# A change to a kernel

A Trainium2 kernel in Tile for eight cores. Each change is traced through the code before it is run; then its result is given, and at the end why.

## The inputs

From the reference program:

~~~python
D_MODEL = 1024
BATCH = 1
SEQ = 1024
DEPTH = 1
CHUNK = 64
N_META = 16
Q_BLOCK = 128
C_CONV = D_MODEL // 2
CONV_K = 31
N_HEADS = D_MODEL // 128
QK_NOPE = 64
QK_ROPE = 32
V_DIM = 64
Q_LORA = 3 * D_MODEL // 8
KV_LORA = D_MODEL // 4
ROPE_THETA = 10000.0
D_ATTN = N_HEADS * V_DIM
D_MIX = C_CONV + D_ATTN
N_IN = 2 * C_CONV + Q_LORA + KV_LORA + QK_ROPE
N_GROUPS = 4
EXPERTS_PER_GROUP = 8
N_EXPERTS = N_GROUPS * EXPERTS_PER_GROUP
TOP_K = 2
D_EXPERT = D_MODEL // 4
MOE_BLOCK = 128
DEEPNORM_ALPHA = (2.0 * DEPTH) ** 0.25
DEEPNORM_BETA = (8.0 * DEPTH) ** -0.25
EPS = 1e-5
NEG_INF = -1e30
kernel_name = 'hybrid_conv_mla_hmoe_deepnorm'
~~~

The reference program's inputs, by name, type and shape, before any split over the cores:

~~~text
x: bfloat16 [1, 1024, 1024]
meta_tokens: bfloat16 [16, 1024]
ln_in_g: bfloat16 [1024]
ln_in_b: bfloat16 [1024]
w_in: bfloat16 [1, 1024, 1696]
conv_w: bfloat16 [1, 31, 512]
conv_b: bfloat16 [1, 512]
conv_ln_g: bfloat16 [1, 512]
conv_ln_b: bfloat16 [1, 512]
q_norm_g: bfloat16 [1, 384]
w_uq: bfloat16 [1, 384, 768]
kv_norm_g: bfloat16 [1, 256]
w_ukv: bfloat16 [1, 256, 1024]
conv_out_g: bfloat16 [1, 512]
attn_out_g: bfloat16 [1, 512]
w_o: bfloat16 [1, 1024, 1024]
ln1_g: bfloat16 [1, 1024]
ln1_b: bfloat16 [1, 1024]
w_rg: bfloat16 [1, 1024, 4]
b_rg: bfloat16 [1, 4]
w_re: bfloat16 [1, 1024, 32]
b_re: bfloat16 [1, 32]
w_gate: bfloat16 [1, 32, 1024, 256]
w_up: bfloat16 [1, 32, 1024, 256]
w_down: bfloat16 [1, 32, 256, 1024]
ln2_g: bfloat16 [1, 1024]
ln2_b: bfloat16 [1, 1024]
~~~

## The kernel

This version passes the check below. Parts that the changes do not touch are left out, as marked.

~~~python
from contextlib import ExitStack
import ml_dtypes
import numpy as np
import concourse.bass as bass
from concourse import mybir
BF = mybir.dt.bfloat16
F32 = mybir.dt.float32
I32 = mybir.dt.int32
U32 = mybir.dt.uint32
ALU = mybir.AluOpType
ACTF = mybir.ActivationFunctionType
AX = mybir.AxisListType
G8 = [list(range(8))]
D = 1024
# ... lines 15 to 22 left out
def _tables():
    half = 16
    inv = 10000.0 ** (-np.arange(half, dtype=np.float64) / half)
    ang = np.arange(1040, dtype=np.float64)[:, None] * inv[None, :]
    c, s = np.cos(ang), np.sin(ang)
    rope = np.concatenate([c, c, -s, s], axis=1).astype(ml_dtypes.bfloat16)
    core = np.zeros((8, 8), np.float32)
# ... lines 30 to 33 left out
            core[p, 4 + g] = p + 8 * g
    eye = np.eye(128)
    tri = (np.arange(128)[:, None] < np.arange(128)[None, :]).astype(np.float64)
    ones = np.ones((128, 128))
    slots = np.tile(np.arange(128)[None, :], (128, 1))
    tok = np.zeros((128, 8, 4))
# ... lines 40 to 46 stand in the diff
    V, S, P, T, SP = nc.vector, nc.scalar, nc.gpsimd, nc.tensor, nc.sync
    rope_np, core_np, consts_np = _tables()
    rope_d = nc.inline_tensor(rope_np, "rope_tab")
    core_d = nc.inline_tensor(core_np, "core_tab")
    consts_d = nc.inline_tensor(consts_np, "const_tab")
    pid = nc.partition_id()
    with ExitStack() as ctx:
        sb = ctx.enter_context(tc.sbuf_pool(name="sb", bufs=1))
        ps = ctx.enter_context(tc.psum_pool(name="ps", bufs=8))
        dr = ctx.enter_context(tc.tile_pool(name="dr", bufs=1, space=bass.MemoryType.DRAM))
# ... lines 57 to 67 stand in the diff
        def small(n=1, dt=F32, p=128):
            cnt[0] += 1
            return sb.tile([p, n], dt, name=f"sm{cnt[0]}")
        def gate(inst, after):
            tc.add_manual_dep(inst.ins, after.ins.name, SYNC, reason="load window")
        xA = et([128, D], BF, "xA")
# ... lines 74 to 86 stand in the diff
        voff = {}
# ... lines 88 to 152 stand in the diff
        S.preload_act_table_set("natural_log_exp_and_others")
        def rsq(var, p=128, ecol=0, n=1):
            r = small(n, p=p)
            l = small(n, p=p)
            S.activation(l[:], var, ACTF.Ln, bias=epst[0:p, ecol:ecol + 1])
            S.activation(r[:], l[:], ACTF.Exp, scale=-0.5)
            return r
        def rsq_newton(var, eps=EPS):
            v = small()
            V.tensor_scalar(out=v[:], in0=var, scalar1=eps, scalar2=None, op0=ALU.add)
# ... lines 163 to 165 left out
            V.tensor_scalar(out=y[:].bitcast(I32), in0=sh[:], scalar1=-1.0, scalar2=float(0x5F3759DF), op0=ALU.mult, op1=ALU.add)
            nh = small()
            V.tensor_scalar(out=nh[:], in0=v[:], scalar1=-0.5, scalar2=None, op0=ALU.mult)
            for _ in range(3):
# ... lines 170 to 172 left out
                V.tensor_scalar(out=y2[:], in0=a[:], scalar1=1.5, scalar2=y[:], op0=ALU.add, op1=ALU.mult)
                y = y2
            return y
        def stats(src, p, n, stt=None):
# ... lines 177 to 183 left out
        vT = st([128, 45], F32, "vT")
# ... lines 185 to 187 left out
        def vcol(nm, k):
            return vT[:, voff[nm] + k:voff[nm] + k + 1]
        xnB = et([16, D], BF, "xnB")
        xnA = et([128, D], BF, "xnA")
        mv = stats(xA, 128, D)
        r = rsq(mv[:, 1:2])
        V.tensor_scalar(out=xnA[:], in0=xA[:], scalar1=mv[:, 0:1], scalar2=r[:], op0=ALU.subtract, op1=ALU.mult)
        mv = stats(xB, 16, D)
        r = rsq(mv[:, 1:2], p=16)
        V.tensor_scalar(out=xnB[:], in0=xB[:], scalar1=mv[:, 0:1], scalar2=r[:], op0=ALU.subtract, op1=ALU.mult)
        wj = bank()
        for _ in range(9):
            T.matmul(wj[:], ident, consts[:, 0:512], start=True, stop=True)
        hT = et([128, 8, 144], BF, "hT")
        hbanks = [bank(BF), bank(BF)]
        for hb in range(2):
            bv = hbanks[hb][:, 0:576].rearrange("p (k n) -> p k n", k=4)
            for kk in range(4):
                k = kk * 2 + hb
                T.transpose(bv[:, kk, 0:128], xnA[:, k * 128:(k + 1) * 128], ident)
                T.transpose(bv[:, kk, 128:144], xnB[:, k * 128:(k + 1) * 128], ident[0:16, 0:16])
        for kk in range(4):
            for hb in range(2):
                bv = hbanks[hb][:, 0:576].rearrange("p (k n) -> p k n", k=4)
                k = kk * 2 + hb
                if hb == 0:
                    V.tensor_scalar(out=hT[:, k, :], in0=bv[:, kk, :], scalar1=vcol("ln_in_g", k), scalar2=vcol("ln_in_b", k),
# ... lines 215 to 239 stand in the diff
        for k in range(8):
            T.matmul(zr[:, 0:32], hT[:, k, 0:128], wqkv[:, k, 640:672], start=(k == 0), stop=(k == 7))
        for k in range(8):
            T.matmul(zr[0:16, 32:64], hT[:, k, 128:144], wqkv[:, k, 640:672], start=(k == 0), stop=(k == 7))
        for j in range(3):
            T.matmul(zr[:, 64:65], sq[:, j * 128:(j + 1) * 128], ones[:, 0:1], start=(j == 0), stop=(j == 2))
        for j in range(2):
            T.matmul(zr[:, 65:66], sqk[:, j, 0:128], ones[:, 0:1], start=(j == 0), stop=(j == 1))
        for j in range(2):
            T.matmul(zr[0:16, 66:67], sqk[:, j, 128:144], ones[:, 0:1], start=(j == 0), stop=(j == 1))
# ... lines 250 to 257 left out
        P.memset(vtok[:], 1.0)
        P.memset(vm[:], 1.0)
        S.activation(qtok[:, 8, 64:96], zr[:, 0:32], ACTF.Copy)
        S.activation(krm[:], zr[0:16, 32:64], ACTF.Copy)
        for hb in range(2):
            b = bank()
            for j in range(3):
                T.matmul(b[:, 0:384], cT[:, j, :], wuq[:, j, hb * 384:(hb + 1) * 384], start=(j == 0), stop=(j == 2))
            src = b[:, 0:384].rearrange("p (h d) -> p h d", h=4)
# ... lines 267 to 272 left out
        V.tensor_tensor(out=ra[:], in0=qtok[:, :, 64:96], in1=rope_t[:, 0:32].unsqueeze(1).broadcast_to([128, 9, 32]), op=ALU.mult)
        V.tensor_tensor(out=rb[:, :, 0:16], in0=qtok[:, :, 80:96], in1=rope_t[:, 32:48].unsqueeze(1).broadcast_to([128, 9, 16]), op=ALU.mult)
        V.tensor_tensor(out=rb[:, :, 16:32], in0=qtok[:, :, 64:80], in1=rope_t[:, 48:64].unsqueeze(1).broadcast_to([128, 9, 16]), op=ALU.mult)
        V.tensor_tensor(out=qtok[:, :, 64:96], in0=ra[:], in1=rb[:], op=ALU.add)
        P.tensor_copy(ktok[:, :, 64:96], qtok[:, 8:9, 64:96].broadcast_to([128, 8, 32]))
        for hb in range(2):
            b = bank()
            for j in range(2):
                T.matmul(b[:], ckT[:, j, 0:128], wukv[:, j, hb * 512:(hb + 1) * 512], start=(j == 0), stop=(j == 1))
            src = b[:].rearrange("p (h d) -> p h d", h=4)
            if hb == 0:
                S.activation(ktok[:, 0:4, 0:64], src[:, :, 0:64], ACTF.Copy, scale=rqk[:, 1:2])
                S.activation(vtok[:, 0:4, 0:64], src[:, :, 64:128], ACTF.Copy, scale=rqk[:, 1:2])
            else:
                V.tensor_scalar(out=ktok[:, 4:8, 0:64], in0=src[:, :, 0:64], scalar1=rqk[:, 1:2], scalar2=None, op0=ALU.mult)
                V.tensor_scalar(out=vtok[:, 4:8, 0:64], in0=src[:, :, 64:128], scalar1=rqk[:, 1:2], scalar2=None, op0=ALU.mult)
        qkT = et([96, 8, 256], BF, "qkT")
        for w, tk in ((0, qtok), (1, ktok)):
            b = bank(BF)
            bv = b[0:96, :].rearrange("p (h n) -> p h n", h=8)
            for h in range(8):
                T.transpose(bv[:, h, :], tk[:, h, :], ident)
            if w == 0:
                S.activation(qkT[:, :, 0:128], bv, ACTF.Copy)
            else:
                V.tensor_copy(qkT[:, :, 128:256], bv)
        qk = et([97, 8, 256], BF, "qk")
        va = et([128, 8, 66], BF, "va")
        V.memset(qk[96:97, :, 128:256], -1.0)
        with tc.collective(replica_groups=G8, shared_outs=[qk[0:96], va[:]], sems=2) as cc:
            s0, s1 = cc.sems
            i0 = cc.remote_dma_broadcast_einops(qk[0:96], qkT[:], remote_sem=s0, rearrange="R P S F -> S P R F")
# ... lines 305 to 313 stand in the diff
        rbm = et([16, 32], BF, "rbm")
        V.tensor_tensor(out=ram[:], in0=krm[:], in1=rope_m[:, 0:32], op=ALU.mult)
        V.tensor_tensor(out=rbm[:, 0:16], in0=krm[:, 16:32], in1=rope_m[:, 32:48], op=ALU.mult)
        V.tensor_tensor(out=rbm[:, 16:32], in0=krm[:, 0:16], in1=rope_m[:, 48:64], op=ALU.mult)
        V.tensor_tensor(out=kmt[:, 64:96], in0=ram[:], in1=rbm[:], op=ALU.add)
        kmT = et([97, 16], BF, "kmT")
        V.memset(kmT[96:97, :], -1.0)
        b = bank(BF)
        T.transpose(b[0:96, 0:16], kmt[:], ident[0:16, 0:16])
        V.tensor_copy(kmT[0:96, :], b[0:96, 0:16])
# ... lines 324 to 329 stand in the diff
        b = bank()
# ... lines 331 to 338 stand in the diff
        def row_max(i):
            mxs = []
            for c in range((i + 4) // 4):
                j0, j1 = c * 4, min(c * 4 + 4, i + 1)
                n = (j1 - j0) * 128
                b = bank()
                T.matmul(b[:, 0:n].rearrange("p (j k) -> p j k", k=128), qk[0:96, i, 0:128], qk[0:96, j0:j1, 128:256], start=True, stop=(j1 != i + 1))
                if j1 == i + 1:
                    T.matmul(b[:, n - 64:n], lo1[:], ng[:], start=False, stop=True)
                mx = small()
                V.tensor_reduce(out=mx[:], in_=b[:, 0:n], axis=AX.X, op=ALU.max)
                mxs.append(mx)
# ... lines 351 to 354 left out
        def max_rows(i0, i1):
            n = i1 - i0
            b = bank()
            for i in range(i0, i1):
                T.matmul(b[96:97, (i - i0) * 128:(i - i0 + 1) * 128], m16[:, i:i + 1], ident, start=True, stop=True)
            S.activation(qk[96:97, i0:i1, 0:128], b[96:97, 0:n * 128].rearrange("p (i n) -> p i n", n=128), ACTF.Copy)
            b = bank()
            for i in range(i0, i1):
                T.matmul(b[0:16, (i - i0) * 128:(i - i0 + 1) * 128], kmT[:], qk[:, i, 0:128], start=True, stop=True)
            S.activation(pm[:, i0:i1, :], b[0:16, 0:n * 128].rearrange("p (i n) -> p i n", n=128), ACTF.Exp, scale=SCALE)
        def attend(i):
            pts = []
            for c in range((i + 4) // 4):
# ... lines 368 to 379 stand in the diff
            for j in range(i + 1):
                T.matmul(ob[:, 0:65], pts[j // 4][:, j % 4, :], va[:, j, 0:65], start=False, stop=(j == i))
            rr = small()
# ... lines 383 to 439 stand in the diff
        V.tensor_scalar(out=cn[:], in0=cps[:], scalar1=mv[:, 0:1], scalar2=r[:], op0=ALU.subtract, op1=ALU.mult)
        V.tensor_tensor(out=cn[:], in0=cn[:], in1=clg_t[:], op=ALU.mult)
        V.tensor_tensor(out=cn[:], in0=cn[:], in1=clb_t[:], op=ALU.add)
        ctn = et([128, 512], BF, "ctn")
        S.activation(ctn[:], cn[:], ACTF.Tanh, scale=0.5)
        cs = et([128, 512], BF, "cs")
        V.scalar_tensor_tensor(out=cs[:], in0=ctn[:], scalar=1.0, in1=cn[:], op0=ALU.add, op1=ALU.mult)
        ssc = small()
        junk = st([128, 512], BF, "junk")
        S.activation(junk[:], cs[:], ACTF.Square, scale=0.5 * 512.0 ** -0.5, accum_out=ssc[:])
        rc = rsq_newton(ssc[:])
        csn = et([128, 512], BF, "csn")
        V.tensor_scalar(out=csn[:], in0=cs[:], scalar1=rc[:], scalar2=0.5 / ALPHA, op0=ALU.mult, op1=ALU.mult)
        cnT = et([128, 512], BF, "cnT")
# ... lines 454 to 463 stand in the diff
            for j in range(4):
                T.matmul(b[:], cnT[:, j * 128:(j + 1) * 128], wo[:, j, hb * 512:(hb + 1) * 512], start=(j == 0), stop=False)
            for k in range(4):
                T.matmul(b[:, k * 128:(k + 1) * 128], hT[:, hb * 4 + k, 0:128], ident, start=False, stop=(k == 3))
            S.activation(base[:, hb * 512:(hb + 1) * 512], b[:], ACTF.Copy)
        wrg = st([128, 8, 36], BF, "wrg")
        b1c = st([128, 8], BF, "b1c")
        V.tensor_copy(b1c[:], vT[:, voff["ln1_b"]:voff["ln1_b"] + 8])
        b = bank()
# ... lines 473 to 495 stand in the diff
            b = bank()
            for j in range(4):
                T.matmul(b[:], aT[:, j * 128:(j + 1) * 128], wo[:, 4 + j, hb * 512:(hb + 1) * 512], start=(j == 0), stop=(j == 3))
            hs = slice(hb * 512, (hb + 1) * 512)
            V.scalar_tensor_tensor(out=t1[:, hs], in0=b[:], scalar=roa[:], in1=base[:, hs], op0=ALU.mult, op1=ALU.add)
            V.bn_stats(out=st1[:, 6 * hb:6 * hb + 6], in_=t1[:, hs])
# ... lines 502 to 522 stand in the diff
            for kk in range(4):
                k = hb * 4 + kk
                T.transpose(b[:, kk * 128:(kk + 1) * 128], xn1[:, k * 128:(k + 1) * 128], ident)
            if hb:
                V.tensor_copy(h1T[:, 4:8, :].rearrange("p k n -> p (k n)"), b[:, 0:512])
            else:
                S.activation(h1T[:, 0:4, :].rearrange("p k n -> p (k n)"), b[:, 0:512], ACTF.Copy)
        lg = bank()
        T.matmul(lg[:, 0:36], ones[0:1, :], brow2[:, 0:36], start=True, stop=False)
        T.matmul(lg[:, 0:36], ones[0:1, :], brow2[:, 36:72], start=False, stop=False)
        for k in range(8):
            T.matmul(lg[:, 0:36], h1T[:, k, :], wrg[:, k, :], start=False, stop=(k == 7))
        gm = small()
        V.tensor_reduce(out=gm[:], in_=lg[:, 0:4], axis=AX.X, op=ALU.max)
        pen = small(4)
        V.tensor_scalar(out=pen[:], in0=lg[:, 0:4], scalar1=gm[:], scalar2=NEG, op0=ALU.is_lt, op1=ALU.mult)
        em = st([128, 32], F32, "em")
        V.tensor_tensor(out=em[:].rearrange("p (g e) -> p g e", g=4), in0=lg[:, 4:36].rearrange("p (g e) -> p g e", g=4),
                        in1=pen[:].unsqueeze(2).broadcast_to([128, 4, 8]), op=ALU.add)
        t8 = small(8)
        V.max(out=t8[:], in_=em[:])
        i8 = small(8, U32)
        V.max_index(out=i8[:], in_max=t8[:], in_values=em[:])
# ... lines 546 to 548 left out
        xall = dr.tile([1024, D], BF, name="xall")
        with tc.collective(replica_groups=G8, shared_outs=[eall[:], xall[:]], sems=2) as cc:
            s0, s1 = cc.sems
            i0 = cc.remote_dma_broadcast_einops(eall[:], eid[:], remote_sem=s0, repeat="R p f -> S p R f")
            i1 = cc.remote_dma_broadcast_einops(xall[:], h1[:], remote_sem=s1, repeat="R p f -> S (R p) f")
            cc.wait_inc(s0, i0, acquire=[eall[:]], expected_ns=2000)
            cc.wait_inc(s1, i1, acquire=[xall[:]], expected_ns=8000)
        ngm = small()
        V.tensor_scalar(out=ngm[:], in0=gm[:], scalar1=-1.0, scalar2=None, op0=ALU.mult)
        gex, gsum = small(4), small()
        S.activation(gex[:], lg[:, 0:4], ACTF.Exp, bias=ngm[:], accum_out=gsum[:])
        dv = small()
        V.tensor_tensor(out=dv[:], in0=t8[:, 1:2], in1=t8[:, 0:1], op=ALU.subtract)
        ev = small()
        S.activation(ev[:], dv[:], ACTF.Exp)
        pre2 = small()
        S.activation(pre2[:], ev[:], ACTF.Tanh)
        den = small()
        V.tensor_scalar(out=den[:], in0=ev[:], scalar1=1.0, scalar2=gsum[:], op0=ALU.add, op1=ALU.mult)
        w0 = small()
        V.reciprocal(out=w0[:], in_=den[:])
        w1 = small()
        V.tensor_tensor(out=w1[:], in0=w0[:], in1=ev[:], op=ALU.mult)
        eidu = small(2, U32)
        V.tensor_scalar(out=eidu[:], in0=i8[:, 0:2], scalar1=7, scalar2=7, op0=ALU.bitwise_and, op1=ALU.logical_shift_left)
        eidf = small(2)
        V.tensor_copy(eidf[:], eidu[:])
        pcol = small()
# ... lines 577 to 583 stand in the diff
        for j, dst in ((0, rt), (1, rt1)):
            V.tensor_tensor(out=dst[:], in0=eall[:, :, j:j + 1].broadcast_to([128, 8, 4]),
                            in1=core_t[:, 4:8].unsqueeze(1).broadcast_to([128, 8, 4]), op=ALU.is_equal)
        V.tensor_tensor(out=rt[:], in0=rt[:], in1=rt1[:], op=ALU.add)
        rkp = bank()
        rkv = rkp[:, 0:32].rearrange("p (r g) -> p r g", r=8)
        T.matmul(rkv, tri, rt[:], start=True, stop=False)
        for r_ in range(7):
            T.matmul(rkv[:, r_ + 1:8, :], ones, rt[:, r_:r_ + 1, :].broadcast_to([128, 7 - r_, 4]), start=False, stop=(r_ == 6))
        key = st([128, 8, 4], BF, "key")
        pen2 = st([128, 8, 4], F32, "pen2")
        V.tensor_scalar(out=pen2[:], in0=rt[:], scalar1=-4096.0, scalar2=4096.0, op0=ALU.mult, op1=ALU.add)
# ... lines 596 to 603 stand in the diff
                T.matmul(ixp[:, 0:3], oh[:, r_, :], tokinf[:, r_, 0:3], start=(r_ == 0), stop=(r_ == 7))
            lo4 = small(3)
            V.tensor_copy(lo4[:], ixp[:, 0:3])
            a = small(1, I32)
            V.tensor_tensor(out=a[:], in0=lo4[:, 0:1], in1=lo4[:, 1:2], op=ALU.add)
            vd = small()
            V.tensor_scalar(out=vd[:], in0=lo4[:, 2:3], scalar1=-4096.0, scalar2=4096.0, op0=ALU.mult, op1=ALU.add)
            s_ = small(1, I32)
            V.scalar_tensor_tensor(out=s_[:], in0=lo4[:, 0:1], scalar=lo4[:, 1:2], in1=vd[:], op0=ALU.add, op1=ALU.add)
            gi.append(a)
# ... lines 614 to 621 stand in the diff
            xg = xgs[g]
            xgT = rot.tile([128, 8, 128], BF, name="xgT")
            for hb in range(2):
                b = bank(BF)
                for kk in range(4):
                    k = hb * 4 + kk
                    T.transpose(b[:, kk * 128:(kk + 1) * 128], xg[:, k * 128:(k + 1) * 128], ident)
                dst = xgT[:, hb * 4:hb * 4 + 4, :].rearrange("p k n -> p (k n)")
                if hb:
                    V.tensor_copy(dst, b[:, 0:512])
                else:
                    S.activation(dst, b[:, 0:512], ACTF.Copy)
            gb, ub = bank(), bank()
            for w, pb in ((wg[g], gb), (wu[g], ub)):
                for q in range(2):
                    for k in range(8):
                        T.matmul(pb[:, q * 128:(q + 1) * 128], w[:, k, q * 128:(q + 1) * 128], xgT[:, k, :], start=(k == 0), stop=(k == 7))
            th2 = rot.tile([128, 256], BF, name="th2")
            S.activation(th2[:], gb[:, 0:256], ACTF.Tanh, scale=0.5)
            sg = rot.tile([128, 256], BF, name="sg")
# ... lines 642 to 648 stand in the diff
                    T.matmul(b[:], at[:, j * 128:(j + 1) * 128], wd[g][:, j, hb * 512:(hb + 1) * 512], start=(j == 0), stop=(j == 1))
                if hb == 0:
# ... lines 651 to 657 stand in the diff
        with tc.collective(replica_groups=G8, shared_outs=[rbuf_d[:]], sems=1) as cc:
            (s0,) = cc.sems
            i0 = cc.remote_dma_broadcast_einops(rbuf_d[:], sbuf_d[:], remote_sem=s0, rearrange="R (S p) f -> S (R p) f")
            cc.wait_inc(s0, i0, acquire=[rbuf_d[:]], expected_ns=8000)
        ys = []
        for j in range(2):
            yy = st([128, D], BF, f"yy{j}")
# ... lines 665 to 671 stand in the diff
            hs = slice(hb * 512, (hb + 1) * 512)
            V.scalar_tensor_tensor(out=t2[:, hs], in0=ys[1][:, hs], scalar=w1[:], in1=t2[:, hs], op0=ALU.mult, op1=ALU.add)
            V.bn_stats(out=st2[:, 6 * hb:6 * hb + 6], in_=t2[:, hs])
        mv2 = small(2)
        V.bn_aggr(out=mv2[:], in_=st2[:])
        r2 = rsq(mv2[:, 1:2])
        fo = st([128, D], BF, "fo")
# ... lines 679 to 687 stand in the diff
~~~

## The check

Each version is built for the chip and then run in the instruction-level simulator with its race detector on. The run must end, and the outputs must be finite and agree with the reference within bounds. A version can fail by a data race, a semaphore race, a deadlock, NaN or inf, wrong values, a read of memory that it has not written, or a refusal by the build. The simulator fills memory that was never written with NaN and refuses most reads of bytes that still belong to an earlier tile. Tile gives a tile its slot at its first write; tiles of one tag take their slots in the order in which the code first writes them, while other ready work may be reordered; a deadlock over slots is found when the kernel is built.

## Change 1, to the kernel above

~~~diff
--- before.py
+++ after.py
@@ -40,7 +40,8 @@
     tok[:, :, 0] = np.arange(128)[:, None]
     tok[:, :, 1] = 128 * np.arange(8)[None, :]
     tok[:, :, 2] = 1.0
-    consts = np.concatenate([eye, tri, ones, slots, tok.reshape(128, 32)], axis=1).astype(ml_dtypes.bfloat16)
+    eye2 = np.concatenate([np.eye(64), np.eye(64)], axis=0)
+    consts = np.concatenate([eye, tri, ones, slots, tok.reshape(128, 32), eye2], axis=1).astype(ml_dtypes.bfloat16)
     return rope, core, consts
 def kernel(tc, ins, outs):
     nc = tc.nc
@@ -57,11 +58,10 @@
         ectx = ctx.enter_context(ExitStack())
         ea = ectx.enter_context(tc.sbuf_pool(name="ea", bufs=1))
         rot = ectx.enter_context(tc.sbuf_pool(name="rot", bufs=2))
-        late = []
         def bank(dt=F32):
             return ps.tile([128, 512 if dt == F32 else 1024], dt, name="bank", tag="bank")
         def st(shape, dt, name):
-            return (late[0] if late else sb).tile(shape, dt, name=name)
+            return sb.tile(shape, dt, name=name)
         def et(shape, dt, name):
             return ea.tile(shape, dt, name=name)
         cnt = [0]
@@ -74,13 +74,14 @@
         xB = et([16, D], BF, "xB")
         SP.dma_start(out=xA[:], in_=ins["x"][0])
         S.dma_start(out=xB[:], in_=ins["meta_tokens"][:, :])
-        consts = st([128, 544], BF, "consts")
+        consts = st([128, 608], BF, "consts")
         S.dma_start(out=consts[:], in_=consts_d[:, :])
         ident = consts[:, 0:128]
         tri = consts[:, 128:256]
         ones = consts[:, 256:384]
         iot = consts[:, 384:512]
         tokinf = consts[:, 512:544].rearrange("p (r c) -> p r c", r=8)
+        eye2 = consts[:, 544:608]
         vecs = et([45, 128], BF, "vecs")
         rows = [("ln_in_g", 8), ("ln_in_b", 8), ("q_norm_g", 3), ("kv_norm_g", 2),
                 ("conv_out_g", 4), ("attn_out_g", 4), ("ln1_g", 8), ("ln1_b", 8)]
@@ -88,65 +89,80 @@
         o = 0
         for nm, n in rows:
             src = ins[nm][:] if nm.startswith("ln_in") else ins[nm][0]
-            S.dma_start(out=vecs[o:o + n, :], in_=src.rearrange("(k p) -> k p", p=128))
+            SP.dma_start(out=vecs[o:o + n, :], in_=src.rearrange("(k p) -> k p", p=128))
             voff[nm] = o
             o += n
         w_in = ins["w_in"][0].rearrange("(k p) n -> p k n", p=128)
         wqkv = et([128, 8, 672], BF, "wqkv")
         for q in range(4):
             SP.dma_start(out=wqkv[:, 2 * q:2 * q + 2, :], in_=w_in[:, 2 * q:2 * q + 2, 1024:1696])
-        cwr = et([31, 512], BF, "cwr")
-        S.dma_start(out=cwr[:], in_=ins["conv_w"][0])
         rope_t = st([128, 64], BF, "rope_t")
-        S.dma_start(out=rope_t[:], in_=rope_d[bass.ds(pid * 128 + 16, 128), :])
-        rope_m = st([16, 64], BF, "rope_m")
-        S.dma_start(out=rope_m[:], in_=rope_d[0:16, :])
-        core_t = st([128, 8], F32, "core_t")
-        S.dma_start(out=core_t[:], in_=core_d[bass.ds(pid, 1), :].broadcast_to([128, 8]))
-        crow = et([1, 512], BF, "crow")
-        S.dma_start(out=crow[:], in_=ins["conv_b"][0:1, :])
-        brow = st([1, 36], BF, "brow")
-        S.dma_start(out=brow[:, 0:4], in_=ins["b_rg"][0:1, :])
-        S.dma_start(out=brow[:, 4:36], in_=ins["b_re"][0:1, :])
+        SP.dma_start(out=rope_t[:], in_=rope_d[bass.ds(pid * 128 + 16, 128), :])
         wuq = et([128, 3, 768], BF, "wuq")
         SP.dma_start(out=wuq[:], in_=ins["w_uq"][0].rearrange("(k p) n -> p k n", p=128))
         wukv = et([128, 2, 1024], BF, "wukv")
         SP.dma_start(out=wukv[:], in_=ins["w_ukv"][0].rearrange("(k p) n -> p k n", p=128))
-        wukvh = et([128, 2, 128], BF, "wukvh")
-        SP.dma_start(out=wukvh[:], in_=ins["w_ukv"][0].rearrange("(k p) n -> p k n", p=128)[:, :, bass.ds(pid * 128, 128)])
+        cw2 = et([16, 128], BF, "cw2")
+        P.memset(cw2[:], 0.0)
+        SP.dma_start(out=cw2[0:15].rearrange("j (t c) -> j t c", t=2),
+                     in_=ins["conv_w"][0][0:30].rearrange("(j t) c -> j t c", t=2)[:, :, bass.ds(pid * 64, 64)])
+        SP.dma_start(out=cw2[15:16, 0:64], in_=ins["conv_w"][0][30:31, bass.ds(pid * 64, 64)])
+        crow = et([1, 64], BF, "crow")
+        SP.dma_start(out=crow[:], in_=ins["conv_b"][0:1, bass.ds(pid * 64, 64)])
+        rope_m = st([16, 64], BF, "rope_m")
+        SP.dma_start(out=rope_m[:], in_=rope_d[0:16, :])
+        core_t = st([128, 8], F32, "core_t")
+        SP.dma_start(out=core_t[:], in_=core_d[bass.ds(pid, 1), :].broadcast_to([128, 8]))
+        brow = st([1, 36], BF, "brow")
+        SP.dma_start(out=brow[:, 0:4], in_=ins["b_rg"][0:1, :])
+        SP.dma_start(out=brow[:, 4:36], in_=ins["b_re"][0:1, :])
         wag = et([128, 8, 1024], BF, "wag")
-        SP.dma_start(out=wag[:, 0:2, :], in_=w_in[:, 0:2, 0:1024])
-        after_a2a1 = []
-        for q in range(1, 4):
-            after_a2a1.append(SP.dma_start(out=wag[:, 2 * q:2 * q + 2, :], in_=w_in[:, 2 * q:2 * q + 2, 0:1024]))
-        def btab(pool, nm, n, src):
-            t = pool.tile([128, n], BF, name=nm)
+        for q in range(4):
+            SP.dma_start(out=wag[:, 2 * q:2 * q + 2, :], in_=w_in[:, 2 * q:2 * q + 2, 0:1024])
+        def btab(nm, n, src):
+            t = st([128, n], BF, nm)
             return t, SP.dma_start(out=t[:], in_=src.broadcast_to([128, n]))
-        clg_t, _ = btab(ea, "clg_t", 512, ins["conv_ln_g"][0:1, :])
-        clb_t, _ = btab(ea, "clb_t", 512, ins["conv_ln_b"][0:1, :])
+        clg_t, _ = btab("clg_t", 512, ins["conv_ln_g"][0:1, :])
+        clb_t, _ = btab("clb_t", 512, ins["conv_ln_b"][0:1, :])
+        paced = []
+        def plo(out, in_):
+            d = SP.dma_start(out=out, in_=in_)
+            if len(paced) >= 2:
+                gate(d, paced[-2])
+            paced.append(d)
+            return d
         wo = st([128, 8, D], BF, "wo")
-        for q in range(4):
-            SP.dma_start(out=wo[:, 2 * q:2 * q + 2, :], in_=ins["w_o"][0].rearrange("(k p) n -> p k n", p=128)[:, 2 * q:2 * q + 2, :])
         wr = st([128, 8, 36], BF, "wr")
-        SP.dma_start(out=wr[:, :, 0:4], in_=ins["w_rg"][0].rearrange("(k p) n -> p k n", p=128))
-        SP.dma_start(out=wr[:, :, 4:36], in_=ins["w_re"][0].rearrange("(k p) n -> p k n", p=128))
-        g1_t, _ = btab(sb, "g1_t", D, ins["ln1_g"][0:1, :])
-        b1_t, _ = btab(sb, "b1_t", D, ins["ln1_b"][0:1, :])
-        wg = [st([128, 8, 256], BF, f"wg{g}") for g in range(3)]
-        wu = [st([128, 8, 256], BF, f"wu{g}") for g in range(3)]
-        wd = [st([128, 2, D], BF, f"wd{g}") for g in range(3)]
-        def load_expert(g):
-            e = pid + 8 * g
-            return [SP.dma_start(out=wg[g][:].unsqueeze(1), in_=ins["w_gate"][0].rearrange("e (k p) f -> p e k f", p=128)[:, bass.ds(e, 1)]),
-                    SP.dma_start(out=wu[g][:].unsqueeze(1), in_=ins["w_up"][0].rearrange("e (k p) f -> p e k f", p=128)[:, bass.ds(e, 1)]),
-                    SP.dma_start(out=wd[g][:].unsqueeze(1), in_=ins["w_down"][0].rearrange("e (k p) f -> p e k f", p=128)[:, bass.ds(e, 1)])]
-        w_dma = [load_expert(g) for g in range(3)]
+        g1_t = st([128, D], BF, "g1_t")
+        b1_t = st([128, D], BF, "b1_t")
+        g2_t = st([128, D], BF, "g2_t")
+        b2_t = st([128, D], BF, "b2_t")
+        wg = [st([128, 8, 256], BF, f"wg{g}") for g in range(4)]
+        wu = [st([128, 8, 256], BF, f"wu{g}") for g in range(4)]
+        wd = [st([128, 2, D], BF, f"wd{g}") for g in range(4)]
         sbuf_d = dr.tile([1024, D], BF, name="sbuf_d")
         rbuf_d = dr.tile([1024, D], BF, name="rbuf_d")
         zt = st([128, D], BF, "zt")
         P.memset(zt[:], 0.0)
+        def load_expert(g):
+            e = pid + 8 * g
+            return [plo(wg[g][:].unsqueeze(1), ins["w_gate"][0].rearrange("e (k p) f -> p e k f", p=128)[:, bass.ds(e, 1)]),
+                    plo(wu[g][:].unsqueeze(1), ins["w_up"][0].rearrange("e (k p) f -> p e k f", p=128)[:, bass.ds(e, 1)]),
+                    plo(wd[g][:].unsqueeze(1), ins["w_down"][0].rearrange("e (k p) f -> p e k f", p=128)[:, bass.ds(e, 1)])]
+        first_paced = [plo(wo[:, 2 * q:2 * q + 2, :], ins["w_o"][0].rearrange("(k p) n -> p k n", p=128)[:, 2 * q:2 * q + 2, :])
+                       for q in range(4)][0]
+        plo(wr[:, :, 0:4], ins["w_rg"][0].rearrange("(k p) n -> p k n", p=128))
+        plo(wr[:, :, 4:36], ins["w_re"][0].rearrange("(k p) n -> p k n", p=128))
+        plo(g1_t[:], ins["ln1_g"][0:1, :].broadcast_to([128, D]))
+        plo(b1_t[:], ins["ln1_b"][0:1, :].broadcast_to([128, D]))
+        load_expert(0)
+        mix_loads = load_expert(1)[0]
+        load_expert(2)
         for r_ in range(8):
-            SP.dma_start(out=sbuf_d[r_ * 128:(r_ + 1) * 128, :], in_=zt[:])
+            plo(sbuf_d[r_ * 128:(r_ + 1) * 128, :], zt[:])
+        ffn_loads = load_expert(3)[0]
+        plo(g2_t[:], ins["ln2_g"][0:1, :].broadcast_to([128, D]))
+        plo(b2_t[:], ins["ln2_b"][0:1, :].broadcast_to([128, D]))
         epst = st([128, 2], F32, "epst")
         V.memset(epst[:, 0:1], EPS)
         V.memset(epst[:, 1:2], EPS / (ALPHA * ALPHA))
@@ -215,25 +231,22 @@
                                     op0=ALU.mult, op1=ALU.add)
                 else:
                     S.activation(hT[:, k, :], bv[:, kk, :], ACTF.Identity, bias=vcol("ln_in_b", k), scale=vcol("ln_in_g", k))
-        for j in range(3):
-            P.tensor_scalar(out=wuq[:, j, :], in0=wuq[:, j, :], scalar1=vcol("q_norm_g", j), scalar2=None, op0=ALU.mult)
-        for j in range(2):
-            P.tensor_scalar(out=wukv[:, j, :], in0=wukv[:, j, :], scalar1=vcol("kv_norm_g", j), scalar2=None, op0=ALU.mult)
-            P.tensor_scalar(out=wukvh[:, j, :], in0=wukvh[:, j, :], scalar1=vcol("kv_norm_g", j), scalar2=None, op0=ALU.mult)
         zq = bank()
         zk = bank()
         for j in range(3):
             for k in range(8):
                 T.matmul(zq[:, j * 128:(j + 1) * 128], wqkv[:, k, j * 128:(j + 1) * 128], hT[:, k, 0:128], start=(k == 0), stop=(k == 7))
         cT = et([128, 3, 128], BF, "cT")
-        V.tensor_copy(cT[:].rearrange("p j n -> p (j n)"), zq[:, 0:384])
+        for j in range(3):
+            V.tensor_scalar(out=cT[:, j, :], in0=zq[:, j * 128:(j + 1) * 128], scalar1=vcol("q_norm_g", j), scalar2=None, op0=ALU.mult)
         sq = et([128, 672], BF, "sq")
         S.activation(sq[:, 0:384], zq[:, 0:384], ACTF.Square, scale=384.0 ** -0.5)
         for j in range(2):
             for k in range(8):
                 T.matmul(zk[:, j * 144:(j + 1) * 144], wqkv[:, k, 384 + j * 128:512 + j * 128], hT[:, k, :], start=(k == 0), stop=(k == 7))
         ckT = et([128, 2, 144], BF, "ckT")
-        V.tensor_copy(ckT[:].rearrange("p j n -> p (j n)"), zk[:, 0:288])
+        for j in range(2):
+            V.tensor_scalar(out=ckT[:, j, :], in0=zk[:, j * 144:(j + 1) * 144], scalar1=vcol("kv_norm_g", j), scalar2=None, op0=ALU.mult)
         S.activation(sq[:, 384:672], zk[:, 0:288], ACTF.Square, scale=256.0 ** -0.5)
         sqk = sq[:, 384:672].rearrange("p (j n) -> p j n", j=2)
         zr = bank()
@@ -305,9 +318,38 @@
             i1 = cc.remote_dma_broadcast_einops(va[:], vtok[:], remote_sem=s1, rearrange="R P S F -> S P R F")
             cc.wait_inc(s0, i0, acquire=[qk[0:96]], expected_ns=2500)
             cc.wait_inc(s1, i1, acquire=[va[:]], expected_ns=3000)
+        uA, uG = bank(), bank()
+        for pb, off in ((uG, 512), (uA, 0)):
+            for k in range(8):
+                T.matmul(pb[:], hT[:, k, 0:128], wag[:, k, off:off + 512], start=(k == 0), stop=(k == 7))
+        th = et([128, 512], F32, "th")
+        S.activation(th[:], uG[:], ACTF.Tanh, scale=0.5)
+        ut = et([128, 512], BF, "ut")
+        V.scalar_tensor_tensor(out=ut[:], in0=th[:], scalar=1.0, in1=uA[:], op0=ALU.add, op1=ALU.mult)
+        uS = et([64, 8, 128], BF, "uS")
+        for hb in range(2):
+            b = bank(BF)
+            bv = b[0:64, 0:512].rearrange("p (s n) -> p s n", s=4)
+            for kk in range(4):
+                T.transpose(bv[:, kk, :], ut[:, (hb * 4 + kk) * 64:(hb * 4 + kk) * 64 + 64], ident)
+            if hb:
+                V.tensor_copy(uS[:, 4:8, :], bv)
+            else:
+                S.activation(uS[:, 0:4, :], bv, ACTF.Copy)
+        U = et([128, 1056], BF, "U")
+        P.memset(U[:, 0:30], 0.0)
+        P.memset(U[:, 1052:1056], 0.0)
+        Ulo = U[0:64, 30:1054].rearrange("p (r n) -> p r n", r=8)
+        Uhi = U[64:128, 29:1053].rearrange("p (r n) -> p r n", r=8)
+        with tc.collective(replica_groups=G8, shared_outs=[Ulo, Uhi], sems=2) as cc:
+            s0, s1 = cc.sems
+            i0 = cc.remote_dma_broadcast_einops(Ulo, uS[:], remote_sem=s0, rearrange="R P S F -> S P R F")
+            i1 = cc.remote_dma_broadcast_einops(Uhi, uS[:], remote_sem=s1, rearrange="R P S F -> S P R F")
+            cc.wait_inc(s0, i0, acquire=[Ulo], expected_ns=2500)
+            cc.wait_inc(s1, i1, acquire=[Uhi], expected_ns=3000)
         mk = bank()
         for j in range(2):
-            T.matmul(mk[0:16, 0:128], ckT[:, j, 128:144], wukvh[:, j, :], start=(j == 0), stop=(j == 1))
+            T.matmul(mk[0:16, 0:128], ckT[:, j, 128:144], wukv[:, j, bass.ds(pid * 128, 128)], start=(j == 0), stop=(j == 1))
         V.tensor_scalar(out=kmt[:, 0:64], in0=mk[0:16, 0:64], scalar1=rm[:], scalar2=None, op0=ALU.mult)
         V.tensor_scalar(out=vm[:, 0:64], in0=mk[0:16, 64:128], scalar1=rm[:], scalar2=None, op0=ALU.mult)
         ram = et([16, 32], BF, "ram")
@@ -324,6 +366,9 @@
         lo1 = st([1, 128], BF, "lo1")
         V.memset(lo1[:], 0.0)
         V.memset(lo1[:, 0:64], 1.0)
+        hi1 = st([1, 128], BF, "hi1")
+        V.memset(hi1[:], 1.0)
+        V.memset(hi1[:, 0:64], 0.0)
         ng = st([1, 64], BF, "ng")
         V.memset(ng[:], NEG)
         mmeta = st([128, 8], F32, "mmeta")
@@ -331,8 +376,7 @@
         for i in range(8):
             T.matmul(b[:, i * 16:(i + 1) * 16], qk[0:96, i, 0:128], kmT[0:96, :], start=True, stop=True)
         first_attn = V.tensor_reduce(out=mmeta[:], in_=b[:, 0:128].rearrange("p (i k) -> p i k", i=8), axis=AX.X, op=ALU.max)
-        for d_ in after_a2a1:
-            gate(d_, first_attn)
+        gate(first_paced, first_attn)
         m16 = st([128, 8], BF, "m16")
         pm = et([16, 8, 128], BF, "pm")
         os_ = et([128, 8, 64], BF, "os_")
@@ -368,12 +412,12 @@
                 j0, j1 = c * 4, min(c * 4 + 4, i + 1)
                 bb = bank()
                 for j in range(j0, j1):
-                    T.matmul(bb[:, (j - j0) * 128:(j - j0 + 1) * 128], qk[:, j, 128:256], qk[:, i, 0:128], start=True, stop=True)
+                    T.matmul(bb[:, (j - j0) * 128:(j - j0 + 1) * 128], qk[:, j, 128:256], qk[:, i, 0:128], start=True, stop=(j != i))
+                    if j == i:
+                        T.matmul(bb[:, (j - j0) * 128:(j - j0) * 128 + 64], hi1[:], ng[:], start=False, stop=True)
                 pt = rot.tile([128, 4, 128], BF, name="pt", bufs=5)
                 n = j1 - j0
                 S.activation(pt[:, 0:n, :], bb[:, 0:n * 128].rearrange("p (j n) -> p j n", n=128), ACTF.Exp, scale=SCALE)
-                if j1 == i + 1:
-                    P.memset(pt[64:128, i - j0, 0:64], 0.0)
                 pts.append(pt)
             ob = bank()
             T.matmul(ob[:, 0:65], pm[:, i, :], vm[:, 0:65], start=True, stop=False)
@@ -383,57 +427,56 @@
             V.reciprocal(out=rr[:], in_=ob[:, 64:65])
             V.tensor_scalar(out=os_[:, i, :], in0=ob[:, 0:64], scalar1=rr[:], scalar2=None, op0=ALU.mult)
             return pts[-1]
-        for i0, i1 in ((0, 4), (4, 6), (6, 8)):
-            for i in range(i0, i1):
+        def maxes(i0, i1):
+            for i in reversed(range(i0, i1)):
                 row_max(i)
             max_rows(i0, i1)
-        for i in range(8):
+        maxes(6, 8)
+        maxes(4, 6)
+        lastp = attend(7)
+        attend(6)
+        maxes(0, 4)
+        for i in (5, 4, 3, 2, 1, 0):
             lastp = attend(i)
         ao = st([128, 512], BF, "ao")
         aov = ao[:].rearrange("p (h d) -> p h d", h=8)
-        uh = et([128, 4, 32], BF, "uh")
-        uall = et([128, 8, 128], BF, "uall")
-        cwT = et([128, 4, 32], F32, "cwT")
-        b = bank(BF)
-        for ct in range(4):
-            T.transpose(b[:, ct * 32:ct * 32 + 31], cwr[:, ct * 128:(ct + 1) * 128], ident[0:31, 0:31])
-        V.tensor_scalar(out=cwT[:, :, 0:31], in0=b[:, 0:128].rearrange("p (c k) -> p c k", c=4)[:, :, 0:31],
-                        scalar1=0.5, scalar2=None, op0=ALU.mult)
-        diag = et([128, 4, 31, 128], BF, "diag")
-        for ct in range(4):
-            for k in range(31):
-                eng = V if ((ct * 31 + k) % 3 == 0) else P
-                eng.tensor_scalar(out=diag[:, ct, k, :], in0=ident, scalar1=cwT[:, ct, k:k + 1], scalar2=None, op0=ALU.mult)
-        uT = et([128, 4, 160], BF, "uT")
-        um = et([128, 4, 16], BF, "um")
-        for ct in range(4):
-            ba = bank()
-            for half, off in ((1, 512), (0, 0)):
-                for k in range(8):
-                    T.matmul(ba[:, half * 144:half * 144 + 144], wag[:, k, off + ct * 128:off + (ct + 1) * 128], hT[:, k, :],
-                             start=(k == 0), stop=(k == 7))
-            th = rot.tile([128, 144], F32, name="th")
-            S.activation(th[:], ba[:, 144:288], ACTF.Tanh, scale=0.5)
-            V.scalar_tensor_tensor(out=uT[:, ct, 32:160], in0=th[:, 0:128], scalar=1.0, in1=ba[:, 0:128], op0=ALU.add, op1=ALU.mult)
-            V.scalar_tensor_tensor(out=um[:, ct, :], in0=th[:, 128:144], scalar=1.0, in1=ba[:, 128:144], op0=ALU.add, op1=ALU.mult)
-        V.tensor_copy(uh[:], uT[:, :, 128:160])
-        with tc.collective(replica_groups=G8, shared_outs=[uall[:]], sems=1) as cc:
-            (s0,) = cc.sems
-            i0 = cc.remote_dma_broadcast_einops(uall[:], uh[:].rearrange("p c n -> p (c n)"), remote_sem=s0, repeat="R P F -> S P R F")
-            cc.wait_inc(s0, i0, acquire=[uall[:]], expected_ns=2500)
         with tc.collective(replica_groups=G8, shared_outs=[aov], sems=1) as cc:
             (s0,) = cc.sems
             i0 = cc.remote_dma_broadcast_einops(aov, os_[:], remote_sem=s0, rearrange="R P S F -> S P R F")
             cc.wait_inc(s0, i0, acquire=[aov], expected_ns=2500)
-        V.tensor_scalar(out=uT[:, :, 0:32], in0=uall[:, bass.ds((pid + 7) % 8, 1), :].rearrange("p o (c n) -> p (o c) n", n=32),
-                        scalar1=core_t[:, 1:2], scalar2=None, op0=ALU.mult)
-        V.scalar_tensor_tensor(out=uT[:, :, 16:32], in0=um[:], scalar=core_t[:, 0:1], in1=uT[:, :, 16:32], op0=ALU.mult, op1=ALU.add)
+        cwT = et([128, 16], BF, "cwT")
+        b = bank(BF)
+        T.transpose(b[:, 0:16], cw2[:], ident[0:16, 0:16])
+        V.tensor_scalar(out=cwT[:], in0=b[:, 0:16], scalar1=0.5, scalar2=None, op0=ALU.mult)
+        dg = et([128, 16, 64], BF, "dg")
+        V.tensor_tensor(out=dg[:], in0=eye2.unsqueeze(1).broadcast_to([128, 16, 64]),
+                        in1=cwT[:].unsqueeze(2).broadcast_to([128, 16, 64]), op=ALU.mult)
+        b = bank()
+        wown = et([128, 2, 8, 2, 64], BF, "wown")
+        for h in range(2):
+            P.tensor_copy(wown[:, h], wag[:, :, bass.ds(pid * 64 + 512 * h, 64)].unsqueeze(2).broadcast_to([128, 8, 2, 64]))
+        for h in range(2):
+            for k in range(8):
+                T.matmul(b[:, h * 16:h * 16 + 16], wown[:, h, k].rearrange("p r c -> p (r c)"),
+                         hT[:, k, 128:144], start=(k == 0), stop=(k == 7))
+        thm = et([128, 16], F32, "thm")
+        S.activation(thm[:], b[:, 16:32], ACTF.Tanh, scale=0.5)
+        V.scalar_tensor_tensor(out=U[0:64, 14:30], in0=thm[0:64], scalar=1.0, in1=b[0:64, 0:16], op0=ALU.add, op1=ALU.mult)
+        V.scalar_tensor_tensor(out=U[64:128, 13:29], in0=thm[64:128], scalar=1.0, in1=b[64:128, 0:16], op0=ALU.add, op1=ALU.mult)
         cps = bank()
-        T.matmul(cps[:], ones[0:1, :], crow[:], start=True, stop=False)
-        for ct in range(4):
-            rg = cps[:, ct * 128:(ct + 1) * 128]
-            for k in range(31):
-                T.matmul(rg, uT[:, ct, 2 + k:130 + k], diag[:, ct, k, :], start=False, stop=(ct == 3 and k == 30))
+        T.matmul(cps[:].rearrange("p (i c) -> p i c", i=8), ones[0:1, :], crow[:].unsqueeze(1).broadcast_to([1, 8, 64]), start=True, stop=False)
+        for i in range(8):
+            for j in range(16):
+                T.matmul(cps[:, i * 64:(i + 1) * 64], U[:, i * 128 + 2 * j:i * 128 + 2 * j + 128], dg[:, j, :],
+                         start=False, stop=(i == 7 and j == 15))
+        co = et([128, 512], BF, "co")
+        S.activation(co[:], cps[:], ACTF.Copy)
+        cps = et([128, 512], BF, "ctok")
+        cpv = cps[:].rearrange("p (s c) -> p s c", s=8)
+        with tc.collective(replica_groups=G8, shared_outs=[cpv], sems=1) as cc:
+            (s0,) = cc.sems
+            i0 = cc.remote_dma_broadcast_einops(cpv, co[:].rearrange("p (i c) -> p i c", i=8), remote_sem=s0, rearrange="R P S F -> S P R F")
+            cc.wait_inc(s0, i0, acquire=[cpv], expected_ns=2500)
         mv = stats(cps, 128, 512)
         r = rsq_newton(mv[:, 1:2])
         cn = et([128, 512], BF, "cn")
@@ -454,10 +497,8 @@
         b = bank(BF)
         for j in range(4):
             T.transpose(b[:, j * 128:(j + 1) * 128], csn[:, j * 128:(j + 1) * 128], ident)
-        S.activation(cnT[:], b[:, 0:512], ACTF.Copy)
-        for j in range(8):
-            nm = ("conv_out_g", j) if j < 4 else ("attn_out_g", j - 4)
-            V.tensor_scalar(out=wo[:, j, :], in0=wo[:, j, :], scalar1=vcol(*nm), scalar2=None, op0=ALU.mult)
+        for j in range(4):
+            S.activation(cnT[:, j * 128:(j + 1) * 128], b[:, j * 128:(j + 1) * 128], ACTF.Copy, scale=vcol("conv_out_g", j))
         base = st([128, D], F32, "base")
         for hb in range(2):
             b = bank()
@@ -473,23 +514,29 @@
         T.matmul(b[0:1, 0:36], ones[0:1, 0:1], brow[:], start=True, stop=False)
         for k in range(8):
             T.matmul(b[0:1, 0:36], b1c[:, k:k + 1], wr[:, k, :], start=False, stop=(k == 7))
-        for k in range(8):
-            V.tensor_scalar(out=wrg[:, k, :], in0=wr[:, k, :], scalar1=vcol("ln1_g", k), scalar2=None, op0=ALU.mult)
+        V.tensor_tensor(out=wrg[:], in0=wr[:], in1=vT[:, voff["ln1_g"]:voff["ln1_g"] + 8].unsqueeze(2).broadcast_to([128, 8, 36]), op=ALU.mult)
         brow2 = st([1, 72], BF, "brow2")
         V.tensor_copy(brow2[:, 0:36], b[0:1, 0:36])
         V.tensor_tensor(out=brow2[:, 36:72], in0=b[0:1, 0:36], in1=brow2[:, 0:36], op=ALU.subtract)
         pre = small()
-        S.activation(pre[:], lastp[:, 0, 0:1], ACTF.Ln)
+        S.activation(pre[:], lastp[:, 0, 0:1], ACTF.Ln, scale=0.0, bias=epst[:, 0:1])
         ssn = small()
         S.activation(junk[:], ao[:], ACTF.Square, scale=512.0 ** -0.5, accum_out=ssn[:])
         ro = rsq(ssn[:])
         roa = small()
         V.tensor_scalar(out=roa[:], in0=ro[:], scalar1=1.0 / ALPHA, scalar2=None, op0=ALU.mult)
         aT = st([128, 512], BF, "aT")
-        b = bank(BF)
-        for j in range(4):
-            T.transpose(b[:, j * 128:(j + 1) * 128], ao[:, j * 128:(j + 1) * 128], ident)
-        V.tensor_copy(aT[:], b[:, 0:512])
+        for hb in range(2):
+            b = bank(BF)
+            for j in (2 * hb, 2 * hb + 1):
+                js = slice(j * 128, (j + 1) * 128)
+                T.transpose(b[:, (j % 2) * 128:(j % 2 + 1) * 128], ao[:, js], ident)
+            for j in (2 * hb, 2 * hb + 1):
+                js = slice(j * 128, (j + 1) * 128)
+                if hb:
+                    S.activation(aT[:, js], b[:, (j % 2) * 128:(j % 2 + 1) * 128], ACTF.Copy, scale=vcol("attn_out_g", j))
+                else:
+                    V.tensor_scalar(out=aT[:, js], in0=b[:, (j % 2) * 128:(j % 2 + 1) * 128], scalar1=vcol("attn_out_g", j), scalar2=None, op0=ALU.mult)
         t1 = st([128, D], F32, "t1")
         st1 = small(12)
         for hb in range(2):
@@ -502,21 +549,15 @@
         mv1 = small(2)
         V.bn_aggr(out=mv1[:], in_=st1[:])
         r1 = rsq(mv1[:, 1:2], ecol=1)
-        ectx.close()
-        lp = ctx.enter_context(tc.sbuf_pool(name="lp", bufs=1, reuse_waits="tile"))
-        late.append(lp)
-        rot = ctx.enter_context(tc.sbuf_pool(name="rot2", bufs=2, reuse_waits="tile"))
-        wg.append(st([128, 8, 256], BF, "wg3"))
-        wu.append(st([128, 8, 256], BF, "wu3"))
-        wd.append(st([128, 2, D], BF, "wd3"))
-        w_dma.append(load_expert(3))
-        g2_t, _ = btab(lp, "g2_t", D, ins["ln2_g"][0:1, :])
-        b2_t, _ = btab(lp, "b2_t", D, ins["ln2_b"][0:1, :])
         xn1 = st([128, D], BF, "xn1")
-        V.tensor_scalar(out=xn1[:], in0=t1[:], scalar1=mv1[:, 0:1], scalar2=r1[:], op0=ALU.subtract, op1=ALU.mult)
+        nmr = small()
+        V.tensor_scalar(out=nmr[:], in0=mv1[:, 0:1], scalar1=r1[:], scalar2=-1.0, op0=ALU.mult, op1=ALU.mult)
+        S.activation(xn1[:, 512:1024], t1[:, 512:1024], ACTF.Identity, bias=nmr[:], scale=r1[:])
+        xn1_i = V.tensor_scalar(out=xn1[:, 0:512], in0=t1[:, 0:512], scalar1=mv1[:, 0:1], scalar2=r1[:], op0=ALU.subtract, op1=ALU.mult)
         h1 = st([128, D], BF, "h1")
-        P.tensor_tensor(out=h1[:], in0=xn1[:], in1=g1_t[:], op=ALU.mult)
-        P.tensor_tensor(out=h1[:], in0=h1[:], in1=b1_t[:], op=ALU.add)
+        for eng, a, b_ in ((V, 0, 640), (P, 640, 1024)):
+            eng.tensor_tensor(out=h1[:, a:b_], in0=xn1[:, a:b_], in1=g1_t[:, a:b_], op=ALU.mult)
+            eng.tensor_tensor(out=h1[:, a:b_], in0=h1[:, a:b_], in1=b1_t[:, a:b_], op=ALU.add)
         h1T = st([128, 8, 128], BF, "h1T")
         for hb in range(2):
             b = bank(BF)
@@ -577,7 +618,7 @@
         V.tensor_copy(pcol[:], tokinf[:, 0, 0:1])
         bidx = small(2, I32)
         V.tensor_scalar(out=bidx[:], in0=eidf[:], scalar1=pcol[:], scalar2=None, op0=ALU.add)
-        ah1 = st([128, D], F32, "ah1")
+        ah1 = base
         P.tensor_scalar(out=ah1[:], in0=h1[:], scalar1=ALPHA, scalar2=None, op0=ALU.mult)
         rt = st([128, 8, 4], BF, "rt")
         rt1 = st([128, 8, 4], BF, "rt1")
@@ -596,8 +637,8 @@
         V.tensor_tensor(out=key[:], in0=rkv, in1=pen2[:], op=ALU.add)
         gi, si = [], []
         for g in range(4):
-            oh = rot.tile([128, 8, 128], BF, name="oh")
-            V.tensor_tensor(out=oh[:], in0=key[:, :, g:g + 1].broadcast_to([128, 8, 128]),
+            oh = wqkv[:].rearrange("p k n -> p (k n)")[:, g * 1024:(g + 1) * 1024].rearrange("p (r n) -> p r n", r=8)
+            V.tensor_tensor(out=oh, in0=key[:, :, g:g + 1].broadcast_to([128, 8, 128]),
                             in1=iot.unsqueeze(1).broadcast_to([128, 8, 128]), op=ALU.is_equal)
             ixp = bank()
             for r_ in range(8):
@@ -614,8 +655,8 @@
             si.append(s_)
         xgs = []
         for g in range(4):
-            xg = rot.tile([128, D], BF, name="xg", bufs=4)
-            P.indirect_dma_start(out=xg[:], out_offset=None, in_=xall[:],
+            xg = wag[:, g, :]
+            P.indirect_dma_start(out=xg, out_offset=None, in_=xall[:],
                                  in_offset=bass.IndirectOffsetOnAxis(ap=gi[g][:, 0:1], axis=0))
             xgs.append(xg)
         for g in range(4):
@@ -642,7 +683,7 @@
             V.scalar_tensor_tensor(out=sg[:], in0=th2[:], scalar=1.0, in1=gb[:, 0:256], op0=ALU.add, op1=ALU.mult)
             at = rot.tile([128, 256], BF, name="at")
             V.scalar_tensor_tensor(out=at[:], in0=sg[:], scalar=0.5, in1=ub[:, 0:256], op0=ALU.mult, op1=ALU.mult)
-            yt = rot.tile([128, D], BF, name="yt", bufs=4)
+            yt = wag[:, 4 + g, :]
             for hb in range(2):
                 b = bank()
                 for j in range(2):
@@ -651,7 +692,7 @@
                     S.activation(yt[:, 0:512], b[:], ACTF.Copy)
                 else:
                     V.tensor_copy(yt[:, 512:1024], b[:])
-            P.indirect_dma_start(out=sbuf_d[:], out_offset=bass.IndirectOffsetOnAxis(ap=si[g][:, 0:1], axis=0), in_=yt[:], in_offset=None,
+            P.indirect_dma_start(out=sbuf_d[:], out_offset=bass.IndirectOffsetOnAxis(ap=si[g][:, 0:1], axis=0), in_=yt, in_offset=None,
                                  bounds_check=1023, oob_is_err=False)
         pre3 = small()
         S.activation(pre3[:], epst[:, 0:1], ACTF.Ln)
@@ -665,7 +706,7 @@
             P.indirect_dma_start(out=yy[:], out_offset=None, in_=rbuf_d[:],
                                  in_offset=bass.IndirectOffsetOnAxis(ap=bidx[:, j:j + 1], axis=0))
             ys.append(yy)
-        t2 = st([128, D], F32, "t2")
+        t2 = t1
         st2 = small(12)
         V.scalar_tensor_tensor(out=t2[:], in0=ys[0][:], scalar=w0[:], in1=ah1[:], op0=ALU.mult, op1=ALU.add)
         for hb in range(2):
@@ -679,9 +720,9 @@
         V.tensor_scalar(out=fo[:], in0=t2[:], scalar1=mv2[:, 0:1], scalar2=r2[:], op0=ALU.subtract, op1=ALU.mult)
         V.tensor_tensor(out=fo[:], in0=fo[:], in1=g2_t[:], op=ALU.mult)
         V.tensor_tensor(out=fo[:], in0=fo[:], in1=b2_t[:], op=ALU.add)
-        fall = st([128, 8, D], BF, "fall")
+        fall = dr.tile([1024, D], BF, name="fall")
         with tc.collective(replica_groups=G8, shared_outs=[fall[:]], sems=1) as cc:
             (s0,) = cc.sems
-            i0 = cc.remote_dma_broadcast_einops(fall[:], fo[:], remote_sem=s0, repeat="R p f -> S p R f")
+            i0 = cc.remote_dma_broadcast_einops(fall[:], fo[:], remote_sem=s0, repeat="R p f -> S (R p) f")
             cc.wait_inc(s0, i0, acquire=[fall[:]])
-        SP.dma_start(out=outs[0][0].rearrange("(r p) f -> p r f", p=128), in_=fall[:])
+        SP.dma_start(out=outs[0][0], in_=fall[:])
~~~

### Trace

1. Hunks in order.
   - `consts` widens to 608 with `eye2`; `late` goes.
   - Small loads move from `S` to `SP`; `cw2`, a 64-wide `crow`, ungated `wag`, `paced` loads and four resident experts arrive.
   - The norm gains move onto `cT` and `ckT`; `wukvh` goes.
   - `uA`/`uG`, `uS`, `U` and a two-semaphore collective are added; `mk` reads `wukv` at a `pid` offset.
   - `hi1` is added and the gate moves to `first_paced`; `attend` masks by matmul; the row order is reversed.
   - The convolution becomes channel-sharded: `dg`, `wown`, `cps`, `co`, `ctok`.
   - The output gains move to `cnT` and `aT`; `wrg` is one op; `ectx.close()` goes; `xn1` and `h1` are split.
   - `oh`, `xg`, `yt`, `ah1` and `t2` become views of older tiles; `fall` becomes DRAM.

2. Convolution index. `Ulo` puts token t at column 30+t, `Uhi` at 29+t. The stationary slice starts at `i * 128 + 2 * j`. For output t, low partitions give position t-30+2j (tap 2j) and high ones t-29+2j (tap 2j+1). `cw2[0:15]` holds row j as taps 2j and 2j+1, and row 15 holds tap 30 with a zero upper half. The transpose gives `cwT[t*64+c, j]`, so `dg[:, j, :]` sums both halves into channel c. At i=0, j=0 it reads columns 0..127; at i=3, j=8, 400..527; at i=7, j=15, 926..1053.

3. Is any byte of `U` read unwritten? Low partitions: memset 0..29, remote 30..1053. High: memset 0..29, remote 29..1052. Column 1053 high comes from `P.memset(U[:, 1052:1056], 0.0)`, so the zero weight meets 0, not NaN. That memset overlaps both remote regions (low 1052..1053, high 1052 and 29). Both memsets precede the collective naming these views in `shared_outs`, so a local write-after-write edge stands there, and remote senders wait for ready signals. The later meta writes take columns 14..29 low and 13..28 high, disjoint from 30.. and 29.. respectively.

4. Meta history. `wown[:, h, k]` flattens to 128 columns, the core's 64 channels twice; h=0 starts at `pid * 64` (the value half) and h=1 at 512 more (the gate, as in `uG`). The largest end is 448+512+64=1024. The h=1 start clears bits in the shared bank only after h=0 stopped, and bits rather than data are cleared, as the Trainium skill's PSUM page says. Meta token m lands at 14+m, position m-16. All partition starts are 0 or 64 and match between `thm`, `b` and `U`.

5. `cps` group. One `start=True` matmul covers all 512 columns with the bias as [1,8,64] against an output of [128,8,64]. All 128 later matmuls have `start=False`, accumulating into 64 columns with M=128, K=128. Does `stop` only at i=7, j=15 matter? That is the single last matmul of the whole-bank group. `co` goes out by slice i to core i; the receiver holds [token, sender, channel], channel s*64+c. The 0.5 of the sigmoid is in `cwT`.

6. Attention mask. `bb` is [key, query]. `hi1` is 1 for keys 64..127, `ng` covers queries 0..63, and the product lands at block offset 0..63: the block the removed `P.memset(pt[64:128, i - j0, 0:64], 0.0)` zeroed. The diagonal block starts with `stop=False`, then adds with `start=False` on the set bits. Earlier blocks in the bank are complete when the next start clears. Exp of about -1e30 times the scale gives 0.

7. Reversed order. `attend(7)` needs row 96 of slot 7 and `pm[:, 7, :]`, written by `maxes(6, 8)`; `attend(5)` uses `maxes(4, 6)` and `attend(3)` uses `maxes(0, 4)`. `m16` production is partly left out, but its per-i form is unchanged. `pt` has five slots; one call needs at most two. `lastp` is now from `attend(0)`, index 0 written, the last allocation, with Ln of `EPS` through `scale=0.0`, finite.

8. Could the pacing hang? `first_paced` on SP waits for `first_attn`. Everything `first_attn` needs (`xA`, `vecs`, `wqkv`, `rope_t`, `wuq`, `wukv`, `rope_m`) and `wag` for the matmuls before it are issued on SP earlier. Each later paced load waits for the one two back, always earlier in the queue. `first_attn` needs no paced load. No cycle follows.

9. PSUM slots. `uG` is written before `uA`, though allocated second; both are freed by the `ut` op, with eight slots. The meta `b` frees after two V ops, independent of `cps`.

10. Gains. `cT`/`ckT` are scaled per feature partition while `sq` still reads raw `zq`/`zk`, as RMS needs. `wuq` and `wukv` lose their scaling, so `mk` reads raw `wukv` with scaled `ckT`; columns `pid*128..+127` match the old `wukvh`. `cnT` and `aT` carry the gain on the contraction partition, replacing the `wo` scaling.

11. Dynamic operands. `bass.ds` on `pid` is now on TensorE and Pool; the code before used it on V and in DMAs. Partition stays in dim 0 and only the free offset is dynamic. The Trainium skill does not say that this is refused.

12. Views. `oh` uses flat columns up to 4096 of 5376 in `wqkv`; `xg` uses `wag` rows 0..3, `yt` rows 4..7. The old readers precede in program order on tracked tiles. `ah1 = base` is written after `t1` consumed `base`; `t2 = t1` after `xn1`. No pool closes, so nothing is released underneath.

13. Space without the early close, in bytes per partition. `ea`: loads and norms about 44,700, projections and attention about 31,000, convolution 14,000: near 90,000. `sb`: experts 49,152, `wo` 16,384, four tables 8,192, `base` and `t1` 8,192, the rest about 26,500: near 108,500 with every small tile padded to 32 bytes. `rot`: 5,120+4,096+3,072=12,288. Near 210,700 against about 208 KiB (212,992), the figure on the Trainium skill's SBUF page. Left-out allocations stop an exact total. It is close but shows no overflow; `diag` (31,744) and the SBUF `fall` (16,384) are gone.

14. Tail. `xn1` upper half is t1*r + (-mean*r), equal to the V form. `h1` splits at 640 with disjoint halves. `fall` uses the same pattern as `xall`, and the output DMA follows the acquire.

15. Weighing. No printed line produces a fault. The riskiest new access is the stationary read of `U` at column 1053, closed by the memset of 1052..1055; behind it stand the near-full SBUF and the dynamic TensorE operand, both only partly decidable from printed lines. The forecast is a pass, with a build refusal as the main alternative.

Verdict before the run: it passes the check (chance of passing: 73 in 100).

### Result

The version passed the check.

## Why change 1 passed

A near version produced NaN or inf:

~~~text
concourse.bass_interp.WorkerFailure: Worker process crashed during simulation: 1 (exit code 1), 2 (exit code 1), 3 (exit code 1), 4 (exit code 1), 5 (exit code 1), 6 (exit code 1), 7 (exit code 1), 8 (exit code 1)
Worker 1 raised bass_rust.NonfiniteError: dt.bfloat16@pt_756_set:[[512, 128], [1, 1]]_acted has 64 nonfinite elements, 50%
(The other workers' errors are in this exception's `raised`, and on stderr.)
~~~

From that version to this one:

~~~diff
--- before.py
+++ after.py
@@ -520,5 +520,5 @@
         V.tensor_tensor(out=brow2[:, 36:72], in0=b[0:1, 0:36], in1=brow2[:, 0:36], op=ALU.subtract)
         pre = small()
-        S.activation(pre[:], lastp[:, 0, 0:1], ACTF.Ln)
+        S.activation(pre[:], lastp[:, 0, 0:1], ACTF.Ln, scale=0.0, bias=epst[:, 0:1])
         ssn = small()
         S.activation(junk[:], ao[:], ACTF.Square, scale=512.0 ** -0.5, accum_out=ssn[:])
~~~

The likeliest place to break was the dummy `Ln` on `lastp`. The order now ends at `attend(0)`. There i = 0 and j0 = 0, so index 0 of the returned `pt` is the diagonal block, and `hi1` times `ng` makes `Exp` write 0 for keys 64..127 at queries 0..63. Column `lastp[:, 0, 0:1]` is query 0, so 64 of its 128 partitions hold 0. A plain `Ln` of 0 is -inf. The near version's message fits: `pt_756`, pattern `[[512, 128], [1, 1]]`, 64 nonfinite elements, 50%; 512 is the row of a [128, 4, 128] `pt`.

`scale=0.0, bias=epst[:, 0:1]` turns the argument into 0·in + `EPS`, finite everywhere, while the operand still keeps the op behind attention. The code and the message decide it: an activation computes func(scale·in + bias).

The plain line also stands in the kernel before the change. There `lastp` came from `attend(7)`, chunk j0 = 4; index 0 was block 4, and the zeroed block sat at index 7 - 4 = 3. Nothing printed reads `pre`, so whether -inf there would spoil a chip's output is not run, though unlikely.

The trace in hindsight. The forecast was right. Step 7 decided it: "Ln of `EPS` through `scale=0.0`, finite". It did not join this to step 6's zeros, and step 15 ranked another access first.

Step 8 is false in "Each later paced load waits for the one two back": the gate needs `len(paced) >= 2`, so the second has none. Its "Everything `first_attn` needs" being "issued on SP earlier" omits `xB` and `consts`, issued on `S`. Neither makes a cycle.

Step 9 is false in "both are freed by the `ut` op": `uG` is last read by the `Tanh`. Step 3 is false where it counts high column 29 in the overlap of the memset of 1052..1055: that column is written by `P.memset(U[:, 0:30], 0.0)`. Its conclusion stands, since both memsets precede the collective.

Steps 6 (value of `NEG`), 7 (`m16`) and 13 leaned on left-out lines; step 11 left a guess. The pass settles that the build accepts the space and the dynamic TensorE operand.

To carry over. When a change reorders a loop whose last tile feeds a dummy activation, work out which block that tile's index 0 now is and whether masking put zeros there; an `Ln` of them needs an argument kept above 0, as `scale=0.0` with a positive bias does.
